# A change to a kernel

A Trainium2 kernel in raw Bass. Each change is traced through the code before it is run; then its result is given, and at the end why.

## The inputs

From the reference program:

~~~python
D_MODEL = 1024
BATCH = 1
SEQ = 512
DEPTH = 1
DEC_BATCH = 1
DEC_SEQ = 1024
PAST_LEN = 128
D_MIX = D_MODEL
A_WIDTH = D_MIX // 2
B_WIDTH = D_MIX - A_WIDTH
CHUNK = 128
A_HEADS = 4
A_HEAD_DIM = A_WIDTH // A_HEADS
POOL_WINDOWS = (2, 4, 8, 16)
B_GROUPS = len(POOL_WINDOWS)
B_GROUP_DIM = B_WIDTH // B_GROUPS
N_GROUPS = 4
EXPERTS_PER_GROUP = 8
N_EXPERTS = N_GROUPS * EXPERTS_PER_GROUP
TOP_K = 2
D_EXPERT = D_MODEL // 2
ROW_BLOCK = 128
N_MOD = 6
LN_EPS = 1e-5
ALPHA = (2.0 * DEPTH) ** 0.25
BETA = (8.0 * DEPTH) ** -0.25
kernel_name = "hybrid_sgu_pool_hmoe_encoder"
_drawn_inputs = setup_inputs
def setup_inputs(seed: int = 0) -> dict:
    key = jax.random.key(seed)
    ks = jax.random.split(key, 26)
    L = DEPTH
    def nrm(k, shape, s):
        return jax.random.normal(k, shape, jnp.float32) * s
    return {
        "x_prompt": nrm(ks[0], (BATCH, SEQ, D_MODEL), 1.0),
        "x_sample": nrm(ks[1], (DEC_BATCH, DEC_SEQ, D_MODEL), 1.0),
        "c_prompt": nrm(ks[2], (BATCH, D_MODEL), 1.0),
        "c_sample": nrm(ks[3], (DEC_BATCH, D_MODEL), 1.0),
        "w_ada": nrm(ks[4], (L, D_MODEL, N_MOD * D_MODEL), D_MODEL ** -0.5),
        "b_ada": nrm(ks[5], (L, N_MOD * D_MODEL), 0.02),
        "w_in": nrm(ks[6], (L, D_MODEL, 2 * A_WIDTH + B_WIDTH), D_MODEL ** -0.5),
        "v_norm_g": 1.0 + nrm(ks[7], (L, A_WIDTH), 0.02),
        "v_norm_b": nrm(ks[8], (L, A_WIDTH), 0.02),
        "w_spatial": nrm(ks[9], (L, A_HEADS, CHUNK, CHUNK), CHUNK ** -0.5),
        "b_spatial": 1.0 + nrm(ks[10], (L, A_HEADS, CHUNK), 0.1),
        "w_pool": nrm(ks[11], (L, B_GROUPS, B_GROUP_DIM, B_GROUP_DIM), B_GROUP_DIM ** -0.5),
        "pool_scale": 1.0 + nrm(ks[12], (L, B_WIDTH), 0.1),
        "w_out": nrm(ks[13], (L, D_MIX, D_MODEL), BETA * D_MIX ** -0.5),
        "ln1_g": 1.0 + nrm(ks[14], (L, D_MODEL), 0.02),
        "ln1_b": nrm(ks[15], (L, D_MODEL), 0.02),
        "w_route_group": nrm(ks[16], (L, D_MODEL, N_GROUPS), D_MODEL ** -0.5),
        "b_route_group": nrm(ks[17], (L, N_GROUPS), 0.01),
        "w_route_expert": nrm(ks[18], (L, D_MODEL, N_EXPERTS), D_MODEL ** -0.5),
        "b_route_expert": nrm(ks[19], (L, N_GROUPS, EXPERTS_PER_GROUP), 0.01),
        "w_gate_up": nrm(ks[20], (L, N_EXPERTS, D_MODEL, 2 * D_EXPERT), D_MODEL ** -0.5),
        "w_down": nrm(ks[21], (L, N_EXPERTS, D_EXPERT, D_MODEL), BETA * D_EXPERT ** -0.5),
        "ln2_g": 1.0 + nrm(ks[22], (L, D_MODEL), 0.02),
        "ln2_b": nrm(ks[23], (L, D_MODEL), 0.02),
    }
def setup_inputs(seed=0):
    import zlib
    import numpy as np
    out = dict(_drawn_inputs(seed))
    spreads = {}
    factors = {'v_norm_g': 5.944,
     'v_norm_b': 8.0,
     'b_route_group': 20.694,
     'b_route_expert': 13.566,
     'ln2_g': 7.961,
     'ln2_b': 8.214,
     'b_spatial': 3.036,
     'pool_scale': 2.76}
    for name, (base, spread) in spreads.items():
        noise = np.random.default_rng([zlib.crc32(name.encode()), seed]).standard_normal(out[name].shape)
        drawn = base * np.exp(spread * noise) if base else spread * noise
        out[name] = __import__('jax').numpy.asarray(drawn.astype(out[name].dtype))
    for name, factor in factors.items():
        out[name] = (out[name] * factor).astype(out[name].dtype)
    return out
~~~

## The kernel

This version passes the check below. Parts that the changes do not touch are left out, as marked.

~~~python
from contextlib import ExitStack
import concourse.bass as bass
from concourse import mybir
F32 = mybir.dt.float32
F32R = mybir.dt.float32r
I32 = mybir.dt.int32
ACT = mybir.ActivationFunctionType
ALU = mybir.AluOpType
AX = mybir.AxisListType
P = 128
D = 1024
KD = D // P
SEQS = (512, 1024)
T = sum(SEQS)
NT = T // P
SEQ_TILES = ((0, SEQS[0] // P), (SEQS[0] // P, NT))
AW = D // 2
HEADS = 4
# ... lines 19 to 21 left out
NE = NG * EPG
DE = D // 2
KE = DE // P
NMOD = 6
EPS = 1e-5
ALPHA = 2.0 ** 0.25
PAIRS = 2 * T
MAXBLK = (PAIRS + NE * P) // P
TAB = MAXBLK + 2
EBLK = T // P
# ... lines 32 to 34 left out
F_SLOTS = 4
F_BANKS = 4
GU_SLOTS = 7
DN_SLOTS = 4
ADA_N = 256
CB = 2 * KD
NCOL = CB + HEADS + len(WINDOWS)
PT = 2 * P
NP = T // PT
# ... lines 44 to 76 left out
def encoder(nc, ins, outs):
    ctx = ExitStack()
    with ctx:
# ... lines 80 to 113 left out
        dn_l = Region(W0 + 2 * GU_SLOTS * 2 * D * 4).take("dn_l", [P, DN_SLOTS, 2, D], F32R)
# ... lines 115 to 253 left out
        dn_h = r.take("dn_h", [P, DN_SLOTS, 2, D], F32R)
# ... lines 255 to 259 left out
        aT_h = r.take("aT_h", [P, KE, P], F32R)
        aT_l = r.take("aT_l", [P, KE, P], F32R)
# ... lines 262 to 284 left out
        y0 = [r.take(f"y0_{s}", [P, D]) for s in range(F_SLOTS)]
        r = Region(W0 + 40 * KB)
        y1 = [r.take(f"y1_{s}", [P, D]) for s in range(F_SLOTS)]
# ... lines 288 to 294 left out
        f_sum = r.take("f_sum", [P, NT])
        f_mean = r.take("f_mean", [P, NT])
        f_sqsum = r.take("f_sqsum", [P, NT])
        f_varr = r.take("f_varr", [P, NT])
# ... lines 299 to 302 left out
        iota_t = r.take("iota_t", [P, T])
# ... lines 304 to 316 left out
        ps = [ctx.enter_context(nc.psum_tensor(f"bank{b}", [P, 512], F32)) for b in range(8)]
        mod_d = nc.dram_tensor("mod_rows", (2, NMOD * D), F32).ap()
        h2_d = nc.dram_tensor("h2_rows", (1 + T, D), F32).ap()
        x1_d = nc.dram_tensor("x1_rows", (T, D), F32).ap()
        y_d = nc.dram_tensor("y_rows", (PAIRS, D), F32).ap()
        x_in = (ins["x_prompt"][0], ins["x_sample"][0])
        y_out = (outs[0][0], outs[1][0])
        def x_rows(q, t):
            return x_in[q][bass.ds((t - SEQ_TILES[q][0]) * P, P), :]
        def bcast(row, n):
            return row.to_broadcast([P, n])
        w_ada = ins["w_ada"][0].rearrange("(k p) n -> p k n", p=P)
        w_in = ins["w_in"][0].rearrange("(k p) n -> p k n", p=P)
        w_out = ins["w_out"][0].rearrange("(k p) n -> p k n", p=P)
        w_gu = ins["w_gate_up"][0].rearrange("e (k p) n -> e p k n", p=P)
        w_dn = ins["w_down"][0].rearrange("e (k p) n -> e p k n", p=P)
        S = {n: sem(n) for n in (
            "c_loaded rows_loaded small_loaded sp_rows_loaded wsp_loaded ident_made c_silu cT_made c_ready c_low mod_init"
            " colsT_made cols_ready wspT_made wspT_ready rowsum_made rowsum_ready off_made off_ready"
            " edge_iota spl_ones"
            " x_loaded xT_made x0_ready x0_used ada_first ada_h_made ada_l_made ada_made mod_hl_made mod_cols mod_made"
            " k_mod k_high k_low win_h_made win_l_made h_ready hT_h_made hT_l_made"
            " late_h_made late_l_made late_made late_row added_h added_l g2_loaded g2_made g2_row g2_added"
            " u_made u_gelu v_made v_gelu v_stats v_rs v_normed p_made p_copied p_kept s_made a_ready"
            " pooled b_made b_copied fb_made fb_copied"
            " mod2_loaded xr_loaded wout_h_made wout_l_made z2_h_made z2_l_made mix_made res_normed"
            " res_ready var_ready rstd_ready shift_ready x1_ready x1_stored h2_ready h2_stored h2T_made h2T_copied"
            " logit_made logit_read"
            " rt_consts sel_ready ranked rank_read pick_ready picked tab_ready eid_ready list_pe list_dve w_act"
# ... lines 346 to 352 stand in the diff
        win_loaded = [sem(f"win_loaded{s}") for s in range(WIN_SLOTS)]
        wout_loaded = [sem(f"wout_loaded{j}") for j in range(KD // 2)]
        gu_loaded = [sem(f"gu_loaded{c}") for c in range(4)]
        y_loaded = [sem(f"y_loaded{s}") for s in range(F_SLOTS)]
        x1_loaded = [sem(f"x1_loaded{g}") for g in range(2)]
        dn_loaded = [sem(f"dn_loaded{c}") for c in range(2)]
        def gu_slot(buf, e, c):
            n = (4 * e + c) % GU_SLOTS
            return buf[:, n, :, :] if isinstance(n, int) else buf[:, bass.ds(n, 1), :, :].rearrange("p a k n -> p (a k) n")
        def dn_slot(buf, e, c):
            n = (2 * e + c) % DN_SLOTS
            return buf[:, n, :, :] if isinstance(n, int) else buf[:, bass.ds(n, 1), :, :].rearrange("p a k n -> p (a k) n")
        def z_cols(pair, s):
            return z2T[:, Z_AT[pair], :, s * P:(s + 1) * P]
        def late_slot(n):
            return n % 2 if n < N_LATE - 1 else 0
        def late_by(i, where):
            return sum((j, POINT_ORDER.index(w)) <= (i, POINT_ORDER.index(where)) for j, w in POINTS)
        def pooled_from(i):
            return 0 if i in FIRST_PAIRS else -EDGE
        block = ctx.enter_context(nc.Block())
        @block.sync
        def _(sp):
# ... lines 376 to 495 left out
            def load_gu(e, c):
# ... lines 497 to 500 left out
                src = w_gu[e, :, 2 * c:2 * c + 2, :] if isinstance(e, int) else w_gu[bass.ds(e, 1), :, 2 * c:2 * c + 2, :].rearrange("a p k n -> p (a k) n")
                sp.dma_start(gu_slot(gu_raw, e, c), src).then_inc(gu_loaded[c], 16)
            def load_dn(e, c):
# ... lines 504 to 507 left out
                src = w_dn[e, :, 2 * c:2 * c + 2, :] if isinstance(e, int) else w_dn[bass.ds(e, 1), :, 2 * c:2 * c + 2, :].rearrange("a p k n -> p (a k) n")
                sp.dma_start(dn_slot(dn_raw, e, c), src).then_inc(dn_loaded[c], 16)
# ... lines 510 to 523 left out
            def expert_of(i):
                return sp.value_load(block_e[0:1, bass.ds(i, 1)], min_val=0, max_val=NE - 1)
            def refill(i, first=False):
# ... lines 527 to 536 left out
                if not first:
                    with sp.If(expert_of(i - 1) < e):
                        with sp.If(e < NE - 1):
                            for c in range(2):
                                sp.wait_ge(S["dn_used"], 2 * i + c - 1)
                                sp.sem_inc(S["sp_carrier"], 1)
                                load_dn((e + 1).with_bounds(min_val=0, max_val=NE - 1), c)
            refill(0, first=True)
            with sp.Fori(1, n_blocks) as i:
                refill(i)
            last_expert = sp.value_load(block_n[0:1, 2:3], min_val=NE - 1, max_val=MAXBLK - 1)
            sp.wait_ge(S["x1_stored"], 16 * NT)
            sp.wait_ge(S["gu_used"], 4 * last_expert)
            def load_x1(t):
                sp.dma_start(fin[t][:], x1_d[bass.ds(t * P, P), :]).then_inc(x1_loaded[t // 6], 16)
            for t in range(6):
                load_x1(t)
            sp.wait_ge(S["gu_used"], 4 * n_blocks)
            sp.wait_ge(S["g2_added"], 16)
            for dst, src in ((g2b[0], mod_d[0:1, 5 * D:6 * D]), (g2b[1], mod_d[1:2, 5 * D:6 * D]),
                             (ln2_g, ins["ln2_g"]), (ln2_b, ins["ln2_b"])):
                sp.dma_start(dst[:], bcast(src, D)).then_inc(S["last_loaded"], 16)
            sp.wait_ge(S["y_scattered"], n_blocks * 16)
            for t in range(NT):
# ... lines 561 to 568 stand in the diff
        @block.gpsimd
        def _(pool):
            st = Steps(pool, S["pool_steps"], S["pool_carrier"])
            st.done(pool.memset(ident[:], 0.0))
            st.sync()
            nc.gpsimd.affine_select(out=ident[:], in_=ident[:], compare_op=ALU.not_equal, fill=1.0, base=0,
                                    pattern=[[-1, P]], channel_multiplier=1).then_inc(S["ident_made"], 1)
            st.done(pool.memset(half_neg[:], -0.5))
            nc.gpsimd.iota(edge_i[:], pattern=[[1, EDGE]], base=0, channel_multiplier=0,
                           allow_small_or_imprecise_dtypes=True).then_inc(S["edge_iota"], 1)
            pool.wait_ge(S["ada_made"], KD + N_OPEN)
            pool.memset(sp_l[:], 1.0).then_inc(S["spl_ones"], 1)
            def power(t):
                pool.wait_ge(S["v_stats"], t + 1)
                nc.gpsimd.tensor_tensor(v_rstd[:], v_mv[:, 1:2], half_neg[:], ALU.pow).then_inc(S["v_rs"], 1)
            def add_low(n):
                c = 2 * D + n * ADA_N
                pool.wait_ge(S["added_h"], 16 * (n + 1))
                nc.gpsimd.dma_start(mod_d[:, c:c + ADA_N], late_rows[n % 2][2:4, :], accum_op=ALU.add).then_inc(S["added_l"], 16)
            def add_rows(i, where):
                if (i, where) in POINTS:
                    n = POINTS.index((i, where))
                    c = 2 * D + n * ADA_N
# ... lines 592 to 595 left out
            def routing_consts():
# ... lines 597 to 603 left out
                for dst, pattern, at, step in ((iota_c[:], [[1, COLS]], 0, 0), (iota_p[:], [[0, 1]], 0, 1), (tiles128[:], [[P, EBLK]], 0, 0),
                                               (rev[:], [[-1, NE]], NE, 0), (first_row[:], [[T, NE]], 0, 0),
# ... lines 606 to 630 left out
            def column(i):
                return pool.value_load(block_c[0:1, bass.ds(i, 1)], min_val=0, max_val=COLS - 1)
            def gather(i, first=False):
# ... lines 634 to 636 left out
                nc.gpsimd.tensor_copy(g_idx[:], table_g[:, bass.ds(0 if first else column(i), 1)]).then_inc(S["idx_ready"], 1)
                pool.wait_ge(S["idx_ready"], i + 1)
                pool.sem_inc(S["pool_carrier"], 1)
                nc.gpsimd.indirect_dma_start(out=xg[:], out_offset=None, in_=h2_d,
                                             in_offset=bass.IndirectOffsetOnAxis(ap=g_idx[:, 0:1], axis=0)).then_inc(S["gathered"], 16)
            def clear_last():
                pool.wait_ge(S["tab_ready"], 3)
                st.done(pool.memset(y_sb[:], 0.0))
                st.done(nc.gpsimd.tensor_copy(s_idx[:], table_s[:, bass.ds(column(last_block), 1)]))
                st.sync()
                nc.gpsimd.indirect_dma_start(out=y_d, out_offset=bass.IndirectOffsetOnAxis(ap=s_idx[:, 0:1], axis=0),
                                             in_=y_sb[:], in_offset=None, bounds_check=PAIRS - 1,
                                             oob_is_err=False).then_inc(S["y_scattered"], 16)
            def scatter(i):
                pool.wait_ge(S["y_scattered"], 16 * i + 16)
                nc.gpsimd.tensor_copy(s_idx[:], table_s[:, bass.ds(column(i), 1)]).then_inc(S["y_idx"], 1)
                pool.wait_ge(S["y_idx"], i + 1)
                pool.wait_ge(S["y_ready"], i + 2)
                pool.sem_inc(S["pool_carrier"], 1)
                nc.gpsimd.indirect_dma_start(out=y_d, out_offset=bass.IndirectOffsetOnAxis(ap=s_idx[:, 0:1], axis=0),
                                             in_=y_sb[:], in_offset=None, bounds_check=PAIRS - 1,
                                             oob_is_err=False).then_inc(S["y_scattered"], 16)
            gather(0, first=True)
            pool.wait_ge(S["g2_row"], 2)
            nc.gpsimd.dma_start(mod_d[:, 5 * D:], g2_rows[:], accum_op=ALU.add).then_inc(S["g2_added"], 16)
            pool.wait_ge(S["eid_ready"], 1)
            n_blocks = pool.value_load(block_n[0:1, 0:1], min_val=NE, max_val=MAXBLK)
            last_block = pool.value_load(block_n[0:1, 1:2], min_val=NE - 1, max_val=MAXBLK - 1)
            gather(1)
            gather(2)
            gather(3)
            clear_last()
            scatter(0)
            with pool.Fori(2, n_blocks) as i:
                gather(i + 2)
                scatter(i - 1)
            nc.gpsimd.iota(iota_t[:], pattern=[[1, T]], base=0, channel_multiplier=0,
                           allow_small_or_imprecise_dtypes=True).then_inc(S["rt_consts"], 1)
# ... lines 675 to 680 stand in the diff
        def _(act):
            act.wait_ge(S["c_loaded"], 32)
            nc.scalar.activation(c_act[:], c_in[:], ACT.Silu).then_inc(S["c_silu"], 1)
            act.wait_ge(S["cT_made"], 1)
            c_ps = ps[6][:, 0:2 * KD].rearrange("p (s k) -> p k s", s=2)
            nc.scalar.activation(c_hl[:, :, 0:2], c_ps, ACT.Copy).then_inc(S["c_ready"], 1)
            nc.scalar.activation(c_cols[:], c_ps, ACT.Copy).then_inc(S["c_ready"], 1)
            def high_first(m):
                act.wait_ge((S["ada_first"], ada_loaded[0])[m], 16)
                part = slice(m * P, (m + 1) * P)
                nc.scalar.activation(ada0_h[0][:, :, part], ada0_raw[0][:, :, part], ACT.Copy).then_inc(S["ada_h_made"], 1)
            def high_ada0(k):
                slot = k % ADA0_SLOTS
                act.wait_ge(ada_loaded[slot], 32 * (k // ADA0_SLOTS + 1) - (16 if slot == 0 else 0))
                if k >= 2:
                    act.wait_ge(S["ada_made"], k - 1)
                nc.scalar.activation(ada0_h[k % 2][:], ada0_raw[slot][:], ACT.Copy).then_inc(S["ada_h_made"], 1)
            for m in range(2):
                high_first(m)
            def copy_x0(b):
                first = 1 if b % 2 == 0 else 0
                nc.scalar.activation(h_raw[0][:, 4 * (b % 2) + first:4 * (b % 2) + 4, b // 2 * P:(b // 2 + 1) * P],
                                     ps[b][:, first * P:].rearrange("p (k m) -> p k m", k=4 - first), ACT.Copy).then_inc(S["x0_ready"], 1)
            def high_h(t):
                half = slice(t % 2 * P, (t % 2 + 1) * P)
                act.wait_ge(S["h_ready"], t - 1)
                nc.scalar.activation(hT_h[t // 2 % 2][:, :, half], h_raw[t // 2 % 2][:, :, half], ACT.Copy).then_inc(S["hT_h_made"], 1)
            def mod_hl_out(k):
# ... lines 709 to 711 left out
                nc.scalar.activation(mod_hl[k % 2][:], ps[6 + k % 2][0:4, 0:ADA_N], ACT.Copy).then_inc(S["mod_hl_made"], 1)
            def high_win(k):
                act.wait_ge(win_loaded[k % WIN_SLOTS], 16 * (k // WIN_SLOTS + 1))
                for part in ((slice(0, AW), slice(AW, 3 * AW)) if k == 0 else (slice(0, 3 * AW),)):
                    nc.scalar.activation(win_h[:, k, part], win_raw[k % WIN_SLOTS][:, part], ACT.Copy).then_inc(S["win_h_made"], 1)
            def k_high(k):
                act.wait_ge(S["k_mod"], k + 1)
                nc.scalar.activation(hT_h[0][:, k, :], h_raw[0][:, k, :], ACT.Copy).then_inc(S["k_high"], 1)
            def open_row(n):
                act.wait_ge(S["ada_made"], KD + n + 1)
                nc.scalar.activation(late_rows[n][:], ps[6 + n][0:4, 0:ADA_N], ACT.Copy).then_inc(S["late_row"], 1)
            mod_hl_out(0)
            act.wait_ge(S["colsT_made"], 1)
            nc.scalar.activation(cols[:], ps[7][:, 0:NCOL], ACT.Copy).then_inc(S["cols_ready"], 1)
# ... lines 726 to 748 left out
            def high_late(n):
# ... lines 750 to 752 left out
                nc.scalar.activation(ada_h[:], ada_raw[late_slot(n)][:], ACT.Copy).then_inc(S["late_h_made"], 1)
# ... lines 754 to 756 left out
            def row_out(i, where):
                if (i, where) in POINTS:
# ... lines 759 to 761 left out
                    nc.scalar.activation(late_rows[n % 2][:], ps[POINT_BANK[where]][0:4, 0:ADA_N], ACT.Copy).then_inc(S["late_row"], 1)
# ... lines 763 to 770 left out
            def copy_p(i, b):
                act.wait_ge(S["p_made"], 2 * i + b + 1)
                act.wait_ge(S["p_kept"], i)
                nc.scalar.activation(pbuf[:, 2 * b:2 * b + 2, HALO:HALO + PT], ps[2 + b][:].rearrange("p (k m) -> p k m", k=2), ACT.Copy).then_inc(S["p_copied"], 1)
            def high_z(t, s, pair):
                if not (isinstance(t, int) and t < 2):
                    act.wait_ge(S["mix_made"], t - 1)
                nc.scalar.activation(z2_h[s][:], z_cols(pair, s), ACT.Copy).then_inc(S["z2_h_made"], 1)
            def high_wout(b):
                for j in range(KD // 2):
                    act.wait_ge(wout_loaded[j], 16 * (b + 1))
                    nc.scalar.activation(wout_h[:, 2 * j:2 * j + 2, 2 * b, :], wout_raw[:, 2 * j:2 * j + 2, 2 * b, :], ACT.Copy).then_inc(S["wout_h_made"], 1)
# ... lines 783 to 793 left out
            nc.scalar.activation(w_spT[:], ps[4][:].rearrange("p (h q) -> p h q", h=HEADS), ACT.Copy).then_inc(S["wspT_ready"], 1)
            act.wait_ge(S["rowsum_made"], 1)
            nc.scalar.activation(sp_r[0:1, :], ps[5][0:1, :], ACT.Copy, scale=-2.0).then_inc(S["rowsum_ready"], 1)
            for i in range(1, NP):
# ... lines 798 to 800 left out
                if i == 1:
                    act.wait_ge(S["off_made"], 1)
                    nc.scalar.activation(s_off[:], ps[4][:].rearrange("p (h q) -> p h q", h=HEADS), ACT.Copy).then_inc(S["off_ready"], 1)
# ... lines 804 to 831 left out
            def copy_h2T(t):
# ... lines 833 to 835 left out
                for b in range(2):
                    last = nc.scalar.activation(h2T[:, 4 * b:4 * b + 4, :], ps[4 + b][:].rearrange("p (k m) -> p k m", k=4), ACT.Copy)
# ... lines 838 to 850 left out
            def high_gu(e, c):
                act.wait_ge(gu_loaded[c], 16 * (e + 1))
                nc.scalar.activation(gu_slot(gu_h, e, c), gu_slot(gu_raw, e, c), ACT.Copy).then_inc(S["gu_split_h"], 1)
            def high_dn(e, c):
                act.wait_ge(dn_loaded[c], 16 * (e + 1))
                nc.scalar.activation(dn_slot(dn_h, e, c), dn_slot(dn_raw, e, c), ACT.Copy).then_inc(S["dn_split_h"], 1)
# ... lines 857 to 861 left out
            def high_aT(i):
                act.wait_ge(S["aT_e_made"], i + 1)
                nc.scalar.activation(aT_h[:], ps[4][:].rearrange("p (k m) -> p k m", k=KE), ACT.Copy).then_inc(S["aT_h_made"], 1)
            def high_xT(i):
                act.wait_ge(S["xgT_made"], i + 1)
                for b in range(2):
                    last = nc.scalar.activation(xT_h[:, 4 * b:4 * b + 4, :], ps[2 + b][:].rearrange("p (k m) -> p k m", k=4), ACT.Copy)
                last.then_inc(S["xT_h_made"], 1)
            act.sem_inc(S["y_ready"], 1)
            def take_y(i):
                act.wait_ge(S["dn_used"], 2 * i + 2)
                act.wait_ge(S["y_scattered"], 16 * i + 16)
                for b in range(2):
                    last = nc.scalar.activation(y_sb[:, 512 * b:512 * (b + 1)], ps[5 + b][:], ACT.Copy)
                last.then_inc(S["y_ready"], 1)
# ... lines 877 to 889 left out
            for b in range(2):
                nc.scalar.activation(g2_rows[:, b * AW:(b + 1) * AW], ps[b][0:2, :], ACT.Copy).then_inc(S["g2_row"], 1)
# ... lines 892 to 895 left out
            last_block = act.value_load(block_n[0:1, 1:2], min_val=NE - 1, max_val=MAXBLK - 1)
            def expert_of(i):
                return act.value_load(block_e[0:1, bass.ds(i, 1)], min_val=0, max_val=NE - 1)
# ... lines 899 to 909 left out
                if first:
                    for c in range(2):
                        high_dn(0, c)
                else:
                    with act.If(expert_of(i - 1) < e):
                        for c in range(2):
                            high_dn(e, c)
                    take_y(i - 1)
                high_aT(i)
            expert_block(0, first=True)
            expert_block(1)
            with act.Fori(2, n_blocks) as i:
                expert_block(i)
            for t in range(NT):
                for c in range(2):
                    last = nc.scalar.activation(diag[:, c, t, :], ident[:], ACT.Copy, scale=wts[:, c, t:t + 1])
            last.then_inc(S["w_act"], 1)
            act.wait_ge(S["list_dve"], 8)
            act.wait_ge(S["dn_used"], 2 * last_block + 2)
            for b in range(2):
                nc.scalar.activation(last_h[:, 512 * b:512 * (b + 1)], ps[5 + b][:], ACT.Copy, scale=last_w[:, 0:1]).then_inc(S["w_act"], 1)
            def f_store(t, lo=0, hi=D):
# ... lines 932 to 937 stand in the diff
                nc.scalar.activation(squares[:], fin[t][:], ACT.Square, bias=f_mean[:, t:t + 1], accum_out=f_sqsum[:, t:t + 1]).then_inc(S["f_squared"], 1)
                if t >= 3:
                    act.wait_ge(S["f_ready"], t - 2)
                    f_store(t - 3)
            for t in (NT - 3, NT - 2):
                act.wait_ge(S["f_ready"], t + 1)
                f_store(t)
            for b in range(2):
                act.wait_ge(S["f_ready"], NT + b)
                f_store(NT - 1, 512 * b, 512 * (b + 1))
            act.wait_ge(S["f_stored"], 16 * (NT + 1))
        @block.vector
        def _(dve):
            st = Steps(dve, S["dve_steps"], S["dve_carrier"])
            nv = nc.vector
            def step(ins):
                st.done(ins)
                st.sync()
            dve.wait_ge(S["edge_iota"], 1)
            for g, w in enumerate(WINDOWS):
                st.done(nv.tensor_scalar(edge_w[:, 0, g, :], edge_i[:], float(w // 2), float(w), ALU.add, ALU.min))
                st.done(nv.tensor_scalar(edge_w[:, 1, g, :], edge_i[:], -1.0, float(EDGE + w // 2), ALU.mult, ALU.add))
# ... lines 960 to 977 left out
            def low_first(m):
                dve.wait_ge(S["ada_h_made"], m + 1)
                part = slice(m * P, (m + 1) * P)
                nv.tensor_tensor(ada0_l[0][:, :, part], ada0_raw[0][:, :, part], ada0_h[0][:, :, part].bitcast(F32), ALU.subtract).then_inc(S["ada_l_made"], 1)
            def low_win(k):
                dve.wait_ge(S["win_h_made"], k + 2)
                part = slice(AW if k == 0 else 0, 3 * AW)
                nv.tensor_tensor(win_l[:, k, part], win_raw[k % WIN_SLOTS][:, part], win_h[:, k, part].bitcast(F32), ALU.subtract).then_inc(S["win_l_made"], 1)
# ... lines 986 to 1036 left out
            for part in (slice(0, HALO), slice(HALO + PT, PW)):
                st.done(nv.memset(pbuf[:, :, part], 0.0))
# ... lines 1039 to 1045 left out
            def modulate(t):
                q, half = 0 if t < SEQ_TILES[0][1] else 1, slice(t % 2 * P, (t % 2 + 1) * P)
# ... lines 1048 to 1052 left out
            def low_h(t):
                half = slice(t % 2 * P, (t % 2 + 1) * P)
# ... lines 1055 to 1057 left out
            def norm_v(t):
# ... lines 1059 to 1064 left out
                nv.tensor_scalar(v_mv[:, 1:2], v_mv[:, 1:2], EPS, None, ALU.add).then_inc(S["v_stats"], 1)
                dve.wait_ge(S["v_rs"], t + 1)
                nv.tensor_scalar(v, v, v_mv[:, 0:1], v_rstd[:, 0:1], ALU.subtract, ALU.mult).then_inc(S["v_normed"], 1)
            def gate_u(i):
                dve.wait_ge(S["off_ready"], 1)
                dve.wait_ge(S["s_made"], i + 1)
                for h in range(HEADS):
                    c = slice(h % 2 * PT, (h % 2 + 1) * PT)
# ... lines 1073 to 1079 left out
            def pool_p(i):
# ... lines 1081 to 1090 left out
                for e, here, first in ((0, i in FIRST_PAIRS, 0), (1, i in LAST_PAIRS, PT - EDGE)):
                    if here:
                        for g, w in enumerate(WINDOWS):
                            c = slice(first + HALO - w // 2, first + HALO - w // 2 + EDGE)
                            st.done(nv.tensor_tensor(abuf[:, g, c], abuf[:, g, c], edge_w[:, e, g, :], ALU.mult))
                        st.sync()
                        for g, w in enumerate(WINDOWS):
                            c = slice(first + HALO - w // 2, first + HALO - w // 2 + EDGE)
                            st.done(nv.tensor_tensor(abuf[:, g, c], abuf[:, g, c], pbuf[:, g, first + HALO:first + HALO + EDGE], ALU.subtract))
                for g, w in enumerate(WINDOWS):
                    c = slice(lo + HALO - w // 2, hi + HALO - w // 2)
# ... lines 1102 to 1109 left out
            def b_out(i):
                dve.wait_ge(S["b_made"], i + 1)
                for b in range(2):
                    scale = cols[:, CB + HEADS + 2 * b:CB + HEADS + 2 * b + 2, None]
                    src = ps[6 + b][:].rearrange("p (g m) -> p g m", g=2)
                    if i not in FIRST_PAIRS:
                        nv.tensor_tensor(z2T[:, Z_AT[i - 1], 4 + 2 * b:6 + 2 * b, PT - EDGE:PT], src[:, :, 0:EDGE], scale.to_broadcast([P, 2, EDGE]), ALU.mult)
                    last = nv.tensor_tensor(z2T[:, Z_AT[i], 4 + 2 * b:6 + 2 * b, 0:PT - EDGE], src[:, :, EDGE:PT], scale.to_broadcast([P, 2, PT - EDGE]), ALU.mult)
# ... lines 1118 to 1184 left out
            def h2_out(t, q):
                dve.wait_ge(S["res_normed"], t + 1)
                nv.tensor_scalar(mv[:, 1:2], stat[:, 1:2], 1.0 / D, EPS, ALU.mult, ALU.add).then_inc(S["var_ready"], 1)
# ... lines 1188 to 1313 left out
            def low_dn(e, c):
                dve.wait_ge(S["dn_split_h"], 2 * e + c + 1)
                nv.tensor_tensor(dn_slot(dn_l, e, c), dn_slot(dn_raw, e, c), dn_slot(dn_h, e, c).bitcast(F32), ALU.subtract).then_inc(S["dn_split_l"], 1)
# ... lines 1317 to 1321 left out
            def low_aT(i):
                dve.wait_ge(S["aT_h_made"], i + 1)
                nv.tensor_tensor(aT_l[:], ps[4][:].rearrange("p (k m) -> p k m", k=KE), aT_h[:].bitcast(F32), ALU.subtract).then_inc(S["aT_l_made"], 1)
# ... lines 1325 to 1331 left out
            def expert_of(i):
                return dve.value_load(block_e[0:1, bass.ds(i, 1)], min_val=0, max_val=NE - 1)
# ... lines 1334 to 1338 left out
            def scatter_table():
                v = ps[7][:, 0:COLS]
                st.done(nv.tensor_tensor(tab_neg[:], v, tab_neg[:], ALU.max))
                step(nv.tensor_scalar(tab_u[:], v, 0.0, float(T), ALU.is_lt, ALU.mult))
# ... lines 1343 to 1373 left out
                expert_block(i)
            last_block = dve.value_load(block_n[0:1, 1:2], min_val=NE - 1, max_val=MAXBLK - 1)
            last_col = dve.value_load(block_c[0:1, bass.ds(last_block, 1)], min_val=0, max_val=COLS - 1)
            last_s = table_s[:, bass.ds(last_col, 1)]
            dve.wait_ge(S["xT_l_made"], n_blocks + 1)
            st.done(nv.tensor_scalar(last_i[:, 0:1], last_s, P - 1, None, ALU.bitwise_and))
            st.done(nv.tensor_scalar(last_i[:, 1:2], last_s, 7, None, ALU.logical_shift_right))
            step(nv.tensor_copy(last_f[:, 2:3], last_s))
            st.done(nv.tensor_copy(last_f[:, 0:2], last_i[:]))
            step(nv.tensor_scalar(last_f[:, 3:4], last_f[:, 2:3], float(T), -float(T), ALU.is_ge, ALU.mult))
            dve.wait_ge(S["rt_consts"], 11)
            nv.tensor_scalar(row_sel[:], iota_t[:, 0:P], last_f[:, 0:1], None, ALU.is_equal).then_inc(S["list_dve"], 1)
            st.done(nv.tensor_scalar(col_sel[:], iota_t[:, 0:2 * NT], last_f[:, 1:2], None, ALU.is_equal))
            step(nv.tensor_tensor(last_f[:, 2:3], last_f[:, 2:3], last_f[:, 3:4], ALU.add))
            nv.tensor_scalar(onehot[:].rearrange("p t m -> p (t m)"), iota_t[:], last_f[:, 2:3], None, ALU.is_equal).then_inc(S["list_dve"], 1)
            dve.wait_ge(S["list_pe"], 4)
            nv.tensor_copy(row_selT[:], ps[7][:, 0:P]).then_inc(S["list_dve"], 1)
            dve.wait_ge(S["list_pe"], 5)
            nv.scalar_tensor_tensor(col_w[:], ps[7][:, 0:2 * NT], 1.0, col_sel[:], ALU.mult, ALU.mult, accum_out=last_w[:, 0:1]).then_inc(S["list_dve"], 1)
            for b in range(2):
                c = slice(512 * b, 512 * (b + 1))
                dve.wait_ge(S["w_act"], 3 + b)
                nv.scalar_tensor_tensor(last_l[:, c], ps[5 + b][:], last_w[:, 0:1], last_h[:, c].bitcast(F32), ALU.mult, ALU.subtract).then_inc(S["list_dve"], 1)
# ... lines 1397 to 1402 stand in the diff
                    last = nv.tensor_tensor(gated[:, c], ps[bank + b][:], g2b[q][:, c], ALU.mult)
                last.then_inc(S["f_gated"], 1)
# ... lines 1405 to 1417 stand in the diff
                dve.wait_ge(S["f_rstd_made"], t + 1)
                nv.scalar_tensor_tensor(fin[t][:, lo:hi], fin[t][:, lo:hi], f_rstd[:, t:t + 1], ln2_b[:, lo:hi], ALU.mult, ALU.add).then_inc(S["f_ready"], 1)
# ... lines 1420 to 1430 stand in the diff
                f_scale(NT - 1, 512 * b, 512 * (b + 1))
        @block.tensor
        def _(pe):
            mm = nc.tensor.matmul
            def warm(bank, n):
                for _ in range(n):
                    mm(ps[bank][:, 0:P], ident[:], ident[:], start=True, stop=True)
            def three(out, lh, ll, rh, rl, start, stop):
                mm(out, lh, rh, start=start, stop=False)
                mm(out, lh, rl, start=False, stop=False)
                return mm(out, ll, rh, start=False, stop=stop)
            def transposes(t, banks, x):
                for k in range(KD):
                    last = nc.tensor.transpose(ps[banks + k // 4][:, (k % 4) * P:(k % 4 + 1) * P], x[:, k * P:(k + 1) * P], ident[:])
                last.then_inc(S["xT_made"], 1)
            def chunk(bank, j, part, k, s, start, stop):
                out, c = ps[bank + j // 2][:, j % 2 * PT:(j % 2 + 1) * PT], slice(part * AW + j * P, part * AW + (j + 1) * P)
                mm(out, win_h[:, k, c], hT_h[s][:, k, :], start=start, stop=False)
                mm(out, win_h[:, k, c], hT_l[s][:, k, :], start=False, stop=False)
                return mm(out, win_l[:, k, c], hT_h[s][:, k, :], start=False, stop=stop)
            def v_part(half, k, s, start, stop):
                c, m = slice(AW, 2 * AW), slice(half * P, (half + 1) * P)
                return three(ps[4 + half][:], hT_h[s][:, k, m], hT_l[s][:, k, m], win_h[:, k, c], win_l[:, k, c], start, stop)
            def ada0_mm(k):
# ... lines 1455 to 1461 left out
                for kk in range(KD):
                    mm(ps[6 + k % 2][0:4, 0:ADA_N], c_hl[:, kk, :], ada0_h[k % 2][:, kk, :], start=kk == 0, stop=False)
                    last = mm(ps[6 + k % 2][0:4, 0:ADA_N], c_hl[:, kk, :], ada0_l[k % ADA0_SLOTS][:, kk, :], start=False, stop=kk == KD - 1)
                last.then_inc(S["ada_made"], 1)
            def mod_columns(k):
                pe.wait_ge(S["mod_hl_made"], k + 1)
                for c in range(2):
                    last = mm(ps[6 + k % 2][:, 2 * c:2 * c + 2], mod_hl[k % 2][:, c * P:(c + 1) * P], pair_sum[:], start=True, stop=True)
# ... lines 1470 to 1477 left out
            def late_mm(i, where):
                if (i, where) in POINTS:
# ... lines 1480 to 1482 left out
                    for kk in range(KD):
                        mm(out, c_hl[:, kk, :], ada_h[:, kk, :], start=kk == 0, stop=False)
                        last = mm(out, c_hl[:, kk, :], ada_l[slot][:, kk, :], start=False, stop=kk == KD - 1)
                    last.then_inc(S["late_made"], 1)
            def spatial(i):
                pe.wait_ge(S["v_normed"], 2 * i + 2)
                for h in range(HEADS):
                    for a in range(2):
                        c = h % 2 * PT + a * P
                        last = mm(ps[4 + h // 2][:, c:c + P], v_sb[:, a, h * P:(h + 1) * P], w_spT[:, h, :], start=True, stop=True)
                last.then_inc(S["s_made"], 1)
            def spatial_weights(j):
# ... lines 1495 to 1500 left out
                elif j == 1:
                    pe.wait_ge(S["wspT_ready"], 1)
                    mm(ps[5][0:1, :], half_neg[:], w_spT[:].rearrange("p h q -> p (h q)"), start=True, stop=True).then_inc(S["rowsum_made"], 1)
                elif j == 2:
                    pe.wait_ge(S["rowsum_ready"], 1)
                    pe.wait_ge(S["sp_rows_loaded"], 32)
                    for h in range(HEADS):
                        last = mm(ps[4][:, h * P:(h + 1) * P], sp_l[:, h * P:(h + 1) * P], sp_r[:, h * P:(h + 1) * P], start=True, stop=True)
# ... lines 1509 to 1511 left out
            def w_pool_mm(i):
                pe.wait_ge(S["pooled"], i + 1)
                lo = pooled_from(i)
                for g, w in enumerate(WINDOWS):
                    c = g % 2 * PT + EDGE
                    last = mm(ps[6 + g // 2][:, c + lo:c + PT - EDGE], w_pool[:, g, :], abuf[:, g, lo + HALO - w // 2:PT - EDGE + HALO - w // 2], start=True, stop=True)
                last.then_inc(S["b_made"], 1)
            def edge_mm(bank):
                for g, w in enumerate(WINDOWS):
                    last = mm(ps[bank][:, g * EDGE:(g + 1) * EDGE], w_pool[:, g, :], abuf[:, g, PT - EDGE + HALO - w // 2:PT + HALO - w // 2], start=True, stop=True)
# ... lines 1522 to 1635 left out
            def route(t):
# ... lines 1637 to 1639 left out
                for k in range(KD):
                    last = mm(ps[5 if t == NT - 1 else 6][:, 0:NG + NE], h2T[:, k, :], router_w[:, k, :], start=k == 0, stop=k == KD - 1)
                last.then_inc(S["logit_made"], 1)
            def rank(j):
# ... lines 1644 to 1646 left out
                mm(out, tri[:], both[:].rearrange("p t e -> p (t e)"), start=True, stop=False)
                mm(out, ones[:], earlier[:].rearrange("p t e -> p (t e)"), start=False, stop=True).then_inc(S["ranked"], 1)
            def pick(j):
                for c in range(2):
                    for t in range(2):
                        pe.wait_ge(S["pick_ready"], 5 * j + 2 * c + t + 2)
                        last = mm(ps[7][:, 0:COLS], pick_in[:, c, t, :], pick_v[:, c, t, :], start=j + c + t == 0, stop=j == 5 and c + t == 2)
                last.then_inc(S["picked"], 1)
            def g2_part(n0, n1):
                pe.wait_ge(S["g2_loaded"], 32)
                pe.wait_ge(S["res_ready"], NT - 1)
                for n in range(n0, n1):
                    b, k = n // KD, n % KD
                    last = mm(ps[b][0:2, :], c_cols[:, k, :], g2_raw[b][:, k, :], start=k == 0, stop=k == KD - 1)
# ... lines 1661 to 1698 left out
            mm(ps[5][0:NE, 0:EBLK], total[:], ones[:, 0:EBLK], start=True, stop=True).then_inc(S["list_pe"], 1)
# ... lines 1700 to 1702 left out
            mm(ps[5][0:TAB, 0:NE + 1], nblk_w[:], tri[0:NE, 0:NE + 1], start=True, stop=True).then_inc(S["list_pe"], 1)
            g2_part(10, 13)
            pe.wait_ge(S["list_dve"], 3)
            for v in range(2):
                last = mm(ps[5][0:1, v * TAB:(v + 1) * TAB], e_col[:, v:v + 1], ident[0:TAB, 0:TAB], start=True, stop=True)
# ... lines 1708 to 1716 left out
            def gate_up(i, e):
# ... lines 1718 to 1722 left out
                for c in range(4):
                    pe.wait_ge(S["gu_split_l"], 4 * e + c + 1)
                    w_h, w_l = gu_slot(gu_h, e, c), gu_slot(gu_l, e, c)
                    for b in range(2):
                        n = slice(512 * b, 512 * (b + 1))
                        for k in range(2):
                            kk = 2 * c + k
                            last = three(ps[b][:], xT_h[:, kk, :], xT_l[:, kk, :], w_h[:, k, n], w_l[:, k, n], kk == 0, kk == KD - 1)
                    last.then_inc(S["gu_used"], 1)
            def a_transposes_e(i):
                pe.wait_ge(S["act_ready"], i + 1)
                if not (isinstance(i, int) and i == 0):
                    pe.wait_ge(S["aT_l_made"], i)
                for k in range(KE):
                    last = nc.tensor.transpose(ps[4][:, k * P:(k + 1) * P], act_a[:, k * P:(k + 1) * P], ident[:])
                last.then_inc(S["aT_e_made"], 1)
            def down(i, e, halves=range(2)):
                pe.wait_ge(S["aT_l_made"], i + 1)
                pe.wait_ge(S["y_ready"], i + 1)
                for c in halves:
                    pe.wait_ge(S["dn_split_l"], 2 * e + c + 1)
                    w_h, w_l = dn_slot(dn_h, e, c), dn_slot(dn_l, e, c)
                    for b in range(2):
                        n = slice(512 * b, 512 * (b + 1))
                        for k in range(2):
# ... lines 1748 to 1753 stand in the diff
            warm(6, 10)
            pe.wait_ge(S["eid_ready"], 1)
            n_blocks = pe.value_load(block_n[0:1, 0:1], min_val=NE, max_val=MAXBLK)
            last_block = pe.value_load(block_n[0:1, 1:2], min_val=NE - 1, max_val=MAXBLK - 1)
            gate_up(0, 0)
            x_transposes(1)
            a_transposes_e(0)
            with pe.Fori(1, n_blocks) as i:
                e_before, e = expert_of(i - 1), expert_of(i)
                gate_up(i, e)
# ... lines 1764 to 1770 stand in the diff
            pe.wait_ge(S["list_dve"], 7)
            mm(ps[7][:, 0:2 * NT], row_selT[:], wts[:].rearrange("p c t -> p (c t)"), start=True, stop=True).then_inc(S["list_pe"], 1)
            pe.wait_ge(S["dn_split_l"], 2 * NE)
            pe.wait_ge(S["w_act"], 2)
            for t in range(NT):
                slot, bank = t % F_SLOTS, 2 * (t % F_BANKS)
                pe.wait_ge(y_loaded[slot], 32 * (t // F_SLOTS + 1))
                if t >= F_BANKS:
# ... lines 1779 to 1784 stand in the diff
                        pe.wait_ge(S["list_dve"], 9 + b)
                    mm(ps[bank + b][:], onehot[:, t, :], last_h[:, n], start=False, stop=False)
                    mm(ps[bank + b][:], onehot[:, t, :], last_l[:, n], start=False, stop=True).then_inc(S["y_summed"], 1)
INPUTS = ["x_prompt", "x_sample", "c_prompt", "c_sample", "w_ada", "b_ada", "w_in", "v_norm_g", "v_norm_b",
          "w_spatial", "b_spatial", "w_pool", "pool_scale", "w_out", "ln1_g", "ln1_b", "w_route_group",
          "b_route_group", "w_route_expert", "b_route_expert", "w_gate_up", "w_down", "ln2_g", "ln2_b"]
OUTPUTS = [(1, 512, D), (1, 1024, D)]
def kernel(**inputs):
    import numpy as np
    from concourse import bacc
    from concourse.bass_utils import run_bass_kernel_spmd
    nc = bacc.Bacc("TRN2", target_bir_lowering=False, num_devices=1)
    arrays, ins = {}, {}
    for name in INPUTS:
        a = np.ascontiguousarray(inputs[name])
        arrays[f"in_{name}"] = a
        ins[name] = nc.dram_tensor(f"in_{name}", a.shape, mybir.dt.from_np(a.dtype), kind="ExternalInput").ap()
    outs = [nc.dram_tensor(f"out_{i}", shape, F32, kind="ExternalOutput").ap() for i, shape in enumerate(OUTPUTS)]
    encoder(nc, ins, outs)
    r = run_bass_kernel_spmd(nc, [arrays], core_ids=[0])
    return tuple(r.results[0][f"out_{i}"] for i in range(len(outs)))
~~~

## The check

Each version is built for the chip and then run in the instruction-level simulator with its race detector on. The run must end, and the outputs must be finite and agree with the reference within bounds. A version can fail by a data race, a semaphore race, a deadlock, NaN or inf, wrong values, a read of memory that it has not written, or a refusal by the build. The simulator fills memory that was never written with NaN and refuses most reads of bytes that still belong to an earlier tile. The race detector takes semaphore waits and drains, with what follows from them, as order. Queue order serves between TensorE's matmuls and transposes, except in the row-tile case below; on another engine it does not order a compute instruction's write after an earlier compute instruction's read, whatever the distance. It also counts as data races, when nothing orders them, two engines on one PSUM bank and 32-partition quadrant, reads included; two matmuls from different row tiles of one tiling mode into one bank and quadrant; and two Pool instructions in which different Q7 cores both read or both write the same 16 partitions, the cores being counted from each operand's start partition. A wait on an engine's compute instruction covers its earlier compute instructions. Most reads of SBUF or PSUM bytes last written under another tensor's name are refused, padding included.

## Change 1, to the kernel above

~~~diff
--- before.py
+++ after.py
@@ -346,7 +346,7 @@
             " idx_ready gathered xgT_made xT_h_made xT_l_made gu_split_h gu_split_l dn_split_h"
             " dn_split_l gu_used dn_used silu_made act_ready aT_e_made aT_h_made aT_l_made y_ready"
             " y_idx y_scattered"
-            " last_loaded y_summed f_gated f_taken f_centre f_squared f_var f_rstd_made f_gained f_ready f_stored"
+            " last_loaded y_half y_summed f_gated f_taken f_centre f_squared f_var f_rstd_made f_gained f_ready f_stored"
             " dve_steps pool_steps dve_carrier pool_carrier sp_carrier"
         ).split()}
         ada_loaded = [sem(f"ada_loaded{s}") for s in range(ADA0_SLOTS)]
@@ -561,8 +561,9 @@
                 s = t % F_SLOTS
                 if t >= F_SLOTS:
                     sp.wait_ge(S["y_summed"], 2 * (t - F_SLOTS + 1))
-                sp.dma_start(y0[s][:], y_d[bass.ds(t * P, P), :]).then_inc(y_loaded[s], 16)
-                sp.dma_start(y1[s][:], y_d[bass.ds(T + t * P, P), :]).then_inc(y_loaded[s], 16)
+                for part in ((slice(0, 512), slice(512, D)) if t == 0 else (slice(0, D),)):
+                    sp.dma_start(y0[s][:, part], y_d[bass.ds(t * P, P), part]).then_inc(y_loaded[s] if part.start == 0 else S["y_half"], 16)
+                    sp.dma_start(y1[s][:, part], y_d[bass.ds(T + t * P, P), part]).then_inc(y_loaded[s] if part.start == 0 else S["y_half"], 16)
                 if 3 <= t < 6:
                     load_x1(2 * t)
                     load_x1(2 * t + 1)
@@ -675,6 +676,8 @@
             pool.wait_ge(S["gathered"], 16 * (n_blocks + 2))
             pool.sem_inc(S["pool_carrier"], 1)
             for t in range(NT):
+                pool.wait_ge(S["f_squared"], t + 1)
+                nc.gpsimd.tensor_scalar(f_varr[:, t:t + 1], f_sqsum[:, t:t + 1], 1.0 / D, EPS, ALU.mult, ALU.add).then_inc(S["f_var"], 1)
                 pool.wait_ge(S["f_var"], t + 1)
                 nc.gpsimd.tensor_tensor(f_rstd[:, t:t + 1], f_varr[:, t:t + 1], half_neg[:], ALU.pow).then_inc(S["f_rstd_made"], 1)
         @block.scalar
@@ -932,6 +935,8 @@
                 q = 0 if t < SEQ_TILES[0][1] else 1
                 nc.scalar.dma_start(y_out[q][bass.ds((t - SEQ_TILES[q][0]) * P, P), lo:hi], fin[t][:, lo:hi]).then_inc(S["f_stored"], 16)
             for t in range(NT):
+                act.wait_ge(S["f_taken"], t + 1)
+                nc.scalar.activation(f_mean[:, t:t + 1], f_sum[:, t:t + 1], ACT.Copy, scale=-1.0 / D).then_inc(S["f_centre"], 1)
                 act.wait_ge(S["f_centre"], t + 1)
                 if t >= 1:
                     act.wait_ge(S["f_squared"], t)
@@ -1397,6 +1402,8 @@
             dve.wait_ge(S["last_loaded"], 64)
             def f_residual(t):
                 q, bank = 0 if t < SEQ_TILES[0][1] else 1, 2 * (t % F_BANKS)
+                if t >= 1:
+                    dve.wait_ge(S["f_taken"], t)
                 for b in range(2):
                     dve.wait_ge(S["y_summed"], 2 * t + b + 1)
                     c = slice(512 * b, 512 * (b + 1))
@@ -1405,13 +1412,8 @@
                 dve.wait_ge(S["f_gated"], t + 1)
                 dve.wait_ge(x1_loaded[t // 6], 96)
                 nv.scalar_tensor_tensor(fin[t][:], fin[t][:], ALPHA, gated[:], ALU.mult, ALU.add, accum_out=f_sum[:, t:t + 1]).then_inc(S["f_taken"], 1)
-                dve.wait_ge(S["f_taken"], t + 1)
-                nv.tensor_scalar(f_mean[:, t:t + 1], f_sum[:, t:t + 1], -1.0 / D, None, ALU.mult).then_inc(S["f_centre"], 1)
-            def f_variance(t):
+            def f_gain(t):
                 dve.wait_ge(S["f_squared"], t + 1)
-                nv.tensor_scalar(f_varr[:, t:t + 1], f_sqsum[:, t:t + 1], 1.0 / D, EPS, ALU.mult, ALU.add).then_inc(S["f_var"], 1)
-            def f_gain(t):
-                dve.wait_ge(S["f_centre"], t + 1)
                 nv.scalar_tensor_tensor(fin[t][:], fin[t][:], f_mean[:, t:t + 1], ln2_g[:], ALU.add, ALU.mult).then_inc(S["f_gained"], 1)
             def f_scale(t, lo=0, hi=D):
                 dve.wait_ge(S["f_gained"], t + 1)
@@ -1420,11 +1422,9 @@
             for t in range(NT):
                 f_residual(t)
                 if t >= 1:
-                    f_variance(t - 1)
                     f_gain(t - 1)
                 if t >= 2:
                     f_scale(t - 2)
-            f_variance(NT - 1)
             f_gain(NT - 1)
             f_scale(NT - 2)
             for b in range(2):
@@ -1748,6 +1748,22 @@
                             kk = 2 * c + k
                             last = three(ps[5 + b][:], aT_h[:, kk, :], aT_l[:, kk, :], w_h[:, k, n], w_l[:, k, n], kk == 0, kk == KE - 1)
                     last.then_inc(S["dn_used"], 1)
+            def down_last():
+                pe.wait_ge(S["aT_h_made"], last_block + 1)
+                pe.wait_ge(S["y_ready"], last_block + 1)
+                pe.wait_ge(S["dn_split_l"], 2 * NE - 1)
+                w_h, w_l = dn_slot(dn_h, NE - 1, 0), dn_slot(dn_l, NE - 1, 0)
+                for b in range(2):
+                    n = slice(512 * b, 512 * (b + 1))
+                    for k in range(2):
+                        mm(ps[5 + b][:], aT_h[:, k, :], w_h[:, k, n], start=k == 0, stop=False)
+                        mm(ps[5 + b][:], aT_h[:, k, :], w_l[:, k, n], start=False, stop=False)
+                pe.wait_ge(S["aT_l_made"], last_block + 1)
+                for b in range(2):
+                    n = slice(512 * b, 512 * (b + 1))
+                    for k in range(2):
+                        last = mm(ps[5 + b][:], aT_l[:, k, :], w_h[:, k, n], start=False, stop=False)
+                last.then_inc(S["dn_used"], 1)
             def expert_of(i):
                 return pe.value_load(block_e[0:1, bass.ds(i, 1)], min_val=0, max_val=NE - 1)
             x_transposes(0)
@@ -1764,7 +1780,7 @@
                 x_transposes(i + 1)
                 down(i - 1, e_before)
                 a_transposes_e(i)
-            down(last_block, NE - 1, (0,))
+            down_last()
             pe.wait_ge(S["list_dve"], 5)
             nc.tensor.transpose(ps[7][:, 0:P], row_sel[:], ident[:]).then_inc(S["list_pe"], 1)
             down(last_block, NE - 1, (1,))
@@ -1779,6 +1795,8 @@
                     pe.wait_ge(S["f_gated"], t - F_BANKS + 1)
                 for b in range(2):
                     n = slice(512 * b, 512 * (b + 1))
+                    if t + b == 1 and b == 1:
+                        pe.wait_ge(S["y_half"], 32)
                     mm(ps[bank + b][:], diag[:, 0, t, :], y0[slot][:, n], start=True, stop=False)
                     mm(ps[bank + b][:], diag[:, 1, t, :], y1[slot][:, n], start=False, stop=False)
                     if t == 0:
~~~

### Trace

1. The diff in order.
 - Names: adds semaphore `y_half`.
 - SP tail: at t=0 the loads of `y0[0]`, `y1[0]` become halves; the first half counts on `y_loaded[0]`, the second on `y_half`.
 - Pool tail: adds `tensor_scalar` from `f_sqsum` to `f_varr`, incrementing `f_var`.
 - ACT tail: adds the `f_mean` write from `f_sum`, incrementing `f_centre`.
 - DVE `f_residual`: a wait on `f_taken` >= t at the top; the `f_taken` >= t+1 wait and the `f_mean` write go.
 - DVE: `f_variance` goes; `f_gain` waits on `f_squared` instead of `f_centre`; the loop calls change accordingly.
 - PE: `down_last()` for half 0 of the last block, banks 5 and 6, and its call.
 - PE tail: a wait on `y_half` >= 32.

2. Semaphore total. The printed names come to roughly 130 to 150, and the lists add a few dozen; some list sizes are left out. One more stays below the 256 on the core that the Trainium skill's overview gives, of which some are reserved, as far as the printed lines show.

3. Split loads. At t=0, `part` is 0:512 and then 512:1024. Two DMAs give `y_loaded[0]` 32, two give `y_half` 32. For t=4, slot 0, two whole loads bring `y_loaded[0]` to 64, and PE waits for 32*(4//4+1)=64. Slots 1 to 3 keep 32 per trip; t=11, slot 3, waits for 96. The counts agree. The Trainium skill's DMA page says only the full increment means landed data: both `y_half` DMAs are in the full 32, as both first halves are in 32 of `y_loaded[0]`. Can a t=4 increment satisfy the t=0 wait? SP issues t=4 only after `y_summed` >= 2, which PE reaches after both waits. No.

4. Reading the second half. `t + b == 1 and b == 1` holds only at t=0, b=1. There PE waits for `y_half` 32 before the matmul on `y0[slot][:, 512:1024]`. At t=1, b=0 the sum is 1 but b is 0, so no wait, and its own whole load is covered by `y_loaded[1]`. Does the t=4 DMA overwrite a half still being written? `y_summed` >= 2 follows the b=1 matmul, which follows `y_half`. Ordered. SP issues both halves without an intervening wait, so PE cannot block SP.

5. `down_last`. The old call waited for `aT_l_made` >= last_block+1, `y_ready` >= last_block+1, and `dn_split_l` >= 2*(31)+0+1 = 63 = 2*NE-1. The new one asks for `aT_h_made` first. Slot: (2*31+0)%4 = 2, the same slot. Products: per bank, k=0 high*high with start, high*low, k=1 likewise; then after `aT_l_made`, low*high for k=0 and 1. That is the same six products per bank, with start once per bank, and banks 5 and 6 are separate, so neither start clears the other's bits. `down(last_block, NE - 1, (1,))` continues with kk=2,3, start false, and stop at kk=3. `dn_used` goes up once per half, giving 2*last_block+2 for ACT.

6. Is `aT_h` ready, and are the banks free? ACT writes `aT_h` once per block, so last_block+1 is the last count and no later write exists. `y_ready` starts at 1 from `sem_inc`; `take_y(last_block-1)` makes last_block+1, after ACT emptied banks 5 and 6. DVE meanwhile reads bank 4 and `aT_h` for `aT_l`; PE writes banks 5 and 6 and only reads `aT_h`. Is there a bank clash with bank 4? None, and bank 7 is written only after the function and `list_dve` >= 5. `dn_split_l` comes from DVE after its wait on `dn_split_h`, so both weights are covered. The closure name `last_block` is assigned before the call.

7. `f_mean` on ACT. ACT waits `f_taken` >= t+1, which is on the DVE instruction giving `f_sum`, then writes column t, then waits `f_centre` >= t+1 before using it as bias. An immediate scale on Copy is legal, as `scale=-2.0` elsewhere shows. Could an older ACT or other access to aliased bytes be unordered? DVE waited `w_act` up to 4 and `rt_consts` 11 before its tail, and ACT's write follows `f_taken` from that DVE, so ACT's own earlier accesses are completed through that chain as well. Each column is written once.

8. `f_varr` on Pool. Pool waits `f_squared` >= t+1 (covers `f_sqsum`), writes column t, waits `f_var` >= t+1, then runs pow. SBUF [P,1] operands all start at partition 0, so core k keeps its own partitions, and the read-back has its semaphore wait. 1/D and EPS as immediates give the same value as before. Aliased earlier bytes are ordered through ACT and DVE as in step 7.

9. `gated` reuse. The removed wait on `f_taken` protected `gated` from being overwritten at t+1. At t=1, `f_residual` waits `f_taken` >= 1 before the first `gated` write; at t=11, `f_taken` >= 11. That closes the write-after-read.

10. `f_gain(t)`. It rewrites `fin[t]` in place and reads `f_mean`. `f_squared` >= t+1 means that ACT has finished reading `fin[t]`; ACT's earlier `f_mean` write is covered by the same wait; `f_taken` t+1 is covered through ACT's wait, so the DVE read-after-write on `fin[t]` holds too. `f_scale` still waits `f_gained` and `f_rstd_made`. The final calls `f_gain(11)`, `f_scale(10)` and the halves of 11 keep their order.

11. Cycles. ACT trip t needs residual(t). DVE reaches it after `f_gain(t-2)` (squared t-1, ACT trip t-2) and `f_scale(t-3)` (Pool rstd t-2, needing squared t-2). ACT at trip t then waits `f_ready` >= t-2, produced in DVE trip t-1, already past. Trip 3: `f_ready` 1 from `f_scale(0)` in DVE trip 2, which needs rstd 1. PE at t=4 waits `f_gated` >= 1, from residual(0). Trip 11: DVE leaves the loop and waits for squared 12, which ACT gives before its `f_ready` >= 9 wait. No circle.

12. Weighing. The riskiest new accesses are DVE's in-place write of `fin[t]` with ACT's `f_mean`, closed by `dve.wait_ge(S["f_squared"], t + 1)`, and the `gated` rewrite, closed by `dve.wait_ge(S["f_taken"], t)`. The reordered sum in `down_last` changes only rounding. Nothing in the printed lines points to a failure, so a pass is expected.

Verdict before the run: it passes the check (chance of passing: 93 in 100).

### Result

The version passed the check.

## Why change 1 passed

A near version failed with a data race:

~~~text
RaceCondition: Single-core race (core 0)
WRITE(fin0_200) without proper synchronization with prior op READ(fin0_200) which is Activation instruction #630, but this WRITE is only synchronized with Activation instructions through #629.
Prior Instruction I-2173 : ACT Activation wait:S[f_centre]>=1 out=[dt.float32@squares_221_set:[[1024, 128], [1, 1024]], dt.float32@f_sqsum_228_set:[[12, 128], [1, 1]]] in=[dt.float32@fin0_200_set:[[1024, 128], [1, 1024]], dt.float32@f_mean_227_set:[[12, 128], [1, 1]], 1, 0] func=ActivationFunctionType.Square  update:S[f_squared]++1
[cut]
~~~

From that version to this one:

~~~diff
--- before.py
+++ after.py
@@ -1414,5 +1414,5 @@
                 nv.scalar_tensor_tensor(fin[t][:], fin[t][:], ALPHA, gated[:], ALU.mult, ALU.add, accum_out=f_sum[:, t:t + 1]).then_inc(S["f_taken"], 1)
             def f_gain(t):
-                dve.wait_ge(S["f_centre"], t + 1)
+                dve.wait_ge(S["f_squared"], t + 1)
                 nv.scalar_tensor_tensor(fin[t][:], fin[t][:], f_mean[:, t:t + 1], ln2_g[:], ALU.add, ALU.mult).then_inc(S["f_gained"], 1)
             def f_scale(t, lo=0, hi=D):
~~~

The easiest place to break is `f_gain(t)`, which rewrites `fin[t]` in place on DVE while ACT's Square may still be reading it.

In the old kernel, `f_variance(t)` ran just before `f_gain(t)` on the same queue, and its `dve.wait_ge(S["f_squared"], t + 1)` protected the rewrite. The change removes `f_variance`, and it moves the `f_centre` increment to an ACT instruction that precedes the Square. `f_gain` now carries `dve.wait_ge(S["f_squared"], t + 1)` itself. That wait covers the Square's read and ACT's earlier `f_mean` write.

The near version waited for `f_centre` there. Its message names the Square as Activation #630, with `wait:S[f_centre]>=1`, so t is 0, and says that the WRITE is synchronized only through #629. Instruction #629 is likely the `f_mean` activation, and the write is likely `f_gain(0)`; the message identifies neither.

The deciding rule is in the message and the stated check: a wait on an engine's compute instruction covers that one and earlier compute instructions of that engine, not the next.

The other risks close too. `gated` is guarded by `dve.wait_ge(S["f_taken"], t)`, the late half-load by `pe.wait_ge(S["y_half"], 32)`, and the low-part products of `down_last` by its wait on `aT_l_made`.

On a chip. No chip run of this version is shown, and a pass in the simulator leaves that open.

The trace in hindsight. The forecast was right. Step 10 decided it: `f_squared` >= t+1 means that ACT has read `fin[t]`, and it covers the `f_mean` write. Recounted: 134 printed names with `y_half`, inside step 2's range; `y_loaded` targets of 32, 64 and 96; 2*31+1 = 63; slot 62%4 = 2; six products per bank; ACT's last loop wait on `f_ready` is 9. Step 2's total rests on left-out list sizes. The aliasing remarks in steps 7 and 8 rest on partly left-out region layouts, and the pass settles them for the simulator. It also settles the `gated` reuse and the cycle question there.

To carry over. When a small statistic moves to another engine and the block that held a wait is removed, check every in-place rewrite for a wait on the last reader. A semaphore raised by an earlier instruction of that reader's engine does not cover it.
